# A change to a kernel

A Trainium2 kernel in raw Bass. Each change is traced through the code before it is run; then its result is given, and at the end why.

## The inputs

From the reference program:

~~~python
D_MODEL = 1024
BATCH = 1
SEQ = 256
DEPTH = 2
N_EVEN = (DEPTH + 1) // 2
N_ODD = DEPTH // 2
EPS = 1e-6
LRU_WIDTH = D_MODEL // 2
LRU_BLOCKS = 8
LRU_BLOCK = LRU_WIDTH // LRU_BLOCKS
CONV_W = 4
LRU_C = 8.0
FOX_HEADS = 8
FOX_HEAD_DIM = (D_MODEL // 2) // FOX_HEADS
FOX_WIDTH = FOX_HEADS * FOX_HEAD_DIM
Q_BLOCK = 128
EVEN_SPLITS = [LRU_WIDTH, 2 * LRU_WIDTH, 2 * LRU_WIDTH + FOX_WIDTH, 2 * LRU_WIDTH + 2 * FOX_WIDTH, 2 * LRU_WIDTH + 3 * FOX_WIDTH]
EVEN_IN = 2 * LRU_WIDTH + 3 * FOX_WIDTH + FOX_HEADS
GLA_HEADS = 4
GLA_DK = (D_MODEL // 2) // GLA_HEADS
GLA_DV = D_MODEL // GLA_HEADS
GLA_RANK = 16
GLA_TAU = 16.0
GLA_CHUNK = 64
GLA_KW = GLA_HEADS * GLA_DK
GLA_VW = GLA_HEADS * GLA_DV
ODD_SPLITS = [GLA_KW, 2 * GLA_KW, 2 * GLA_KW + GLA_VW, 2 * GLA_KW + 2 * GLA_VW]
ODD_IN = 2 * GLA_KW + 2 * GLA_VW + GLA_RANK
D_FF = 2816
N_EXPERTS = 8
TOP_K = 2
D_FF_EXPERT = 3584
N_MIXERS = 4
GROUP_W = D_MODEL // N_MIXERS
HEAD_DIM = 64
FFN_RESID = 0.5
SC_WIDTH = 3
def setup_inputs(seed=0):
    out = dict(first_inputs(seed))
    for name, value in second_inputs(seed + 1).items():
        if name != "x":
            out[name + "_2"] = value
    return out
def setup_inputs(seed=0):
    import zlib
    import numpy as np
    out = dict(_drawn_inputs(seed))
    spreads = {}
    factors = {'ev_ga_b': 8.0,
     'ev_gx_b': 8.0,
     'ev_f_b': 84.68,
     'od_gate_b': 8.159,
     'rk_k_a_2': 32.498,
     'od_head_norm': 2.757}
    for name, (base, spread) in spreads.items():
        noise = np.random.default_rng([zlib.crc32(name.encode()), seed]).standard_normal(out[name].shape)
        drawn = base * np.exp(spread * noise) if base else spread * noise
        out[name] = __import__('jax').numpy.asarray(drawn.astype(out[name].dtype))
    for name, factor in factors.items():
        out[name] = (out[name] * factor).astype(out[name].dtype)
    return out
~~~

## The kernel

This version passes the check below. Parts that the changes do not touch are left out, as marked.

~~~python
import math
from contextlib import ExitStack
import concourse.bass as bass
from concourse import mybir
F32 = mybir.dt.float32
F32R = mybir.dt.float32r
ALU = mybir.AluOpType
ACT = mybir.ActivationFunctionType
AX = mybir.AxisListType
P = 128
S = 256
TT = S // P
D = 1024
KT = D // P
F_DENSE = 2816 // P
NE = 8
GW = 512
GROUPS = 3584 // GW
RING = 6
# ... lines 20 to 45 left out
def build(nc, A, out):
    ctx = ExitStack()
    with ctx:
# ... lines 49 to 76 left out
        EV_FFN = phase("ffn", tiles=F_DENSE, w1=A["ev_ffn_w1"], w3=A["ev_ffn_w3"], w2=A["ev_ffn_w2"])
        OD_PROJ = phase("proj", w=A["od_w_in"][0], cols=OD_COLS)
        OD_OUT = phase("out", w=A["od_w_out"][0])
        MOE = phase("moe", groups=NE * GROUPS, w1=A["od_exp_w1"][0], w3=A["od_exp_w3"][0], w2=A["od_exp_w2"][0])
        HY = []
        for l in range(2):
            f1 = phase("ffn", tiles=F_DENSE, w1=A["ffn1_w_gate_2"][l:l + 1],
                       w3=A["ffn1_w_up_2"][l:l + 1], w2=A["ffn1_w_down_2"][l:l + 1])
            pr = phase("proj", w=A["w_in_2"][l], cols=HY_COLS)
            ou = phase("out", w=A["w_out_2"][l], order=MIX_ORDER)
            f2 = phase("ffn", tiles=F_DENSE, w1=A["ffn2_w_gate_2"][l:l + 1],
                       w3=A["ffn2_w_up_2"][l:l + 1], w2=A["ffn2_w_down_2"][l:l + 1])
# ... lines 89 to 91 left out
        for ph in plan:
# ... lines 93 to 97 left out
        WHI = sb("whi_ring", [P, RING, 1024], F32R)
        WLO = sb("wlo_ring", [P, RING, 1024], F32R)
        XHI = sb("xhi", [P, KT, S], F32R)
        XLO = sb("xlo", [P, KT, S], F32R)
# ... lines 102 to 139 left out
        BANKS = ctx.enter_context(nc.psum_tensor("bank", [P, 8, 512], F32))
        BANK = [BANKS[:, i, :] for i in range(8)]
# ... lines 142 to 145 left out
        names = """hi_ready lo_ready chunk_used bank_free silu_ready hidhi_made
        hid_ready h_ready y_ready ssq_ready root_of_ssq y_ssq y_gained y_mean root_of_y diag_ready tp_ready xhi_ready x_ready ident_ready first_tp first_ready consts_ready cols_tp cols_ready
        loads_done gbc_used dve_order act_order pool_order router_ready msk_ready pos_mm flag_ready
        hng_ready hnh_ready hnl_ready psel_ready first_gath xgh_ready xgl_ready m_silu m_hid m_tp m_hidhi m_hidlo
        aux_mm aux_free yeh_ready yel_ready last_comb d_silu d_hid d_tp d_hidhi d_hidlo
# ... lines 151 to 232 left out
        RTP = [nc.alloc_sbuf_tensor_at(f"rt{part}", [P, KT, NE], F32R, offset=ARENA_AT + 4 * (c.at + i * KT * NE))
               for i, part in enumerate(("hi", "lo"))]
# ... lines 235 to 270 left out
        N_GROUPS = NE * GROUPS
        def m_chunk(G, i):
            return MOE["c0"] + (i if G == 0 else 12 * G - 4 + i)
# ... lines 274 to 307 left out
        G, YSQ = c(2, S), c(2, S)
# ... lines 309 to 324 left out
        def wait(eng, name, n):
            if not isinstance(n, int) or n > 0:
                eng.wait_ge(s[name], n)
        @block.sync
        def _(sp):
            def load(c_, slot, src):
                if not isinstance(c_, int) or c_ >= RING:
                    sp.wait_ge(s["lo_ready"], c_ - RING + 1)
                sp.dma_start(RAW[:, slot, :].rearrange("p (k n) -> p k n", k=src.shape[1]) if src.shape[1] * src.shape[2] == 1024
                             else RAW[:, slot, 0:src.shape[1] * src.shape[2]].rearrange("p (k n) -> p k n", k=src.shape[1]),
                             src).then_inc(raw_full[slot], 16)
            def columns(w, at_, n):
                return w[:, bass.ds(at_, n)].rearrange("(k p) n -> p k n", p=P)
            def rows(w, at_):
                return w[bass.ds(at_, P), :].rearrange("p (k n) -> p k n", k=1)
            sp.dma_start(FIRST_ROWS, vec(A["norm_mix"][0])).then_inc(first_loaded, 16)
            for t in range(TT):
                sp.dma_start(H[:, t, :], A["x"][0, t * P:(t + 1) * P, :]).then_inc(x_loaded[t], 16)
            for ph in plan:
                c0 = ph["c0"]
                if ph["kind"] == "proj":
                    for _, n, pieces in ph["units"]:
                        for i, x, k0, kn in pieces:
                            load(c0 + i, (c0 + i) % RING, columns(ph["w"][k0 * P:(k0 + kn) * P, :], x, n))
                elif ph["kind"] == "out":
                    for i, kt in enumerate(ph.get("order", range(KT))):
                        load(c0 + i, (c0 + i) % RING, rows(ph["w"], kt * P))
                elif ph["kind"] == "moe":
# ... lines 353 to 361 stand in the diff
                            e, g = divmod(G - 1, GROUPS)
                            for j in range(4):
                                c_ = m_chunk(G, (8 if G < N_GROUPS else 0) + j)
                                load(c_, c_ % RING, rows(ph["w2"][e], g * GW + j * P))
                else:
                    F = ph["tiles"]
                    w1, w3 = ph["w1"].rearrange("e k n -> e k n"), ph["w3"]
                    w2 = ph["w2"].rearrange("e f n -> (e f) n")
                    def w13(e, j, c_, slot):
                        for w in (w1, w3):
                            load(c_, slot % RING, columns(w[e], j * P, P))
                            c_, slot = c_ + 1, slot + 1
                    w13(0, 0, c0, c0)
                    w13(0, 1, c0 + 2, c0 + 2)
                    load(c0 + 4, (c0 + 4) % RING, rows(w2, 0))
                    with sp.Fori(1, F // 2) as i:
                        b = c0 + 6 * i - 1
                        w13(0, 2 * i, b, c0 + 5)
                        load(b + 2, (c0 + 7) % RING, rows(w2, (2 * i - 1) * P))
                        w13(0, 2 * i + 1, b + 3, c0 + 8)
                        load(b + 5, (c0 + 10) % RING, rows(w2, (2 * i) * P))
                    load(c0 + 3 * F - 1, (c0 + 3 * F - 1) % RING, rows(w2, (F - 1) * P))
            sp.wait_ge(s["h_ready"], 2 * 11)
            sp.dma_start(out[0].rearrange("(t p) d -> p t d", p=P), H[:, :, :]).then_inc(s["out_done"], 16)
            sp.wait_ge(s["out_done"], 16)
        gbc_list = [A["norm_ffn"][1], A["norm_final"]]
# ... lines 388 to 392 left out
        def _(pool):
# ... lines 394 to 433 left out
            for lv in range(6):
                half = 1 << lv
                nb = P // (2 * half)
# ... lines 437 to 439 left out
                select(part, ALU.is_ge, 0.0, [[-2 * half, nb], [0, half]], 0, 1)
                select(part, ALU.is_ge, 0.0, [[2 * half, nb], [0, half]], half - 1, -1)
            nc.gpsimd.iota(IOTA[:, :], [[1, P]], base=0, channel_multiplier=0,
                           allow_small_or_imprecise_dtypes=True).then_inc(s["consts_ready"], 1)
            for i, g in enumerate(gbc_list):
# ... lines 445 to 482 left out
        def _(pe):
# ... lines 484 to 492 left out
            def unit(ph, u, lo=0, hi=KT, banks=None):
                row, n, pieces = ph["units"][u]
                q = ph["q0"] + u
                if lo == 0:
                    wait(pe, "bank_free", q if banks else q - 1)
                for i, _, k0, kn in pieces:
                    c_ = ph["c0"] + i
                    wh, wl = (w[:, c_ % RING, 0:kn * n].rearrange("p (k n) -> p k n", k=kn) for w in (WHI, WLO))
                    for kt in range(max(k0, lo), min(k0 + kn, hi)):
                        kk = kt - k0
                        if kk == 0:
                            wait(pe, "lo_ready", c_ + 1)
                        x_wait(u == 0, kt)
                        for t in range(TT if row else 1):
                            for a, (w, x) in enumerate(((wh, XHI), (wh, XLO), (wl, XHI))):
                                st, sp_ = (kt == 0 and a == 0), (kt == KT - 1 and a == 2)
                                if row:
                                    last = mm(banks[t] if banks else row_bank(q, n, t), x[:, kt, t * P:(t + 1) * P], w[:, kk, :],
                                              start=st and (n > 256 or t == 0), stop=sp_, skip_group_check=True)
                                else:
                                    last = mm(BANK[q % 2][0:n, 0:S], w[:, kk, :], x[:, kt, :],
                                              start=st, stop=sp_)
                        if kk == kn - 1:
                            last.then_inc(s["chunk_used"], 1)
            def up(c_, slot, q, qb, first, n):
                wait(pe, "bank_free", q - 1)
                for half in range(2):
                    wait(pe, "lo_ready", c_ + half + 1)
                    wh, wl = wslot((slot + half) % RING, KT)
                    for kt in range(KT):
                        if first and half == 0:
                            pe.wait_ge(s["x_ready"], nxt("x_ready"))
                        xh, xl = XHI[:, kt, :], XLO[:, kt, :]
                        for a, (w, x) in enumerate(((wh, xh), (wh, xl), (wl, xh))):
                            last = mm(BANK[qb][:, half * S:half * S + n], w[:, kt, :], x,
                                      start=(kt == 0 and a == 0), stop=(kt == KT - 1 and a == 2))
                    last.then_inc(s["chunk_used"], 1)
            def down(c_, slot, t_, b, banks, start=False, stop=False):
                wait(pe, "lo_ready", c_ + 1)
                wait(pe, "hid_ready", t_ + 1)
                wh, wl = WHI[:, slot % RING, :], WLO[:, slot % RING, :]
                for t, pair in enumerate(banks):
                    for a, (x, w) in enumerate(((HIDHI, wh), (HIDHI, wl), (HIDLO, wh))):
                        for h in range(2):
                            last = mm(pair[h][:, :], x[:, b, t * P:(t + 1) * P], w[:, h * 512:(h + 1) * 512],
                                      start=(start and a == 0), stop=(stop and a == 2), skip_group_check=True)
                    if stop and t < TT - 1:
                        last.then_inc(s["y_ready"], 1)
                last.then_inc(s["chunk_used"], 1)
            def ffn(ph, m=0, T=None, first=True, n=S, banks=YB, start=True):
                T = T or ph["tiles"]
                cs, qs, ts = ph["c0"], ph["q0"], ph["t0"]
                c_, q, t_ = cs + 6 * m, qs + 2 * m, ts + 2 * m
                up(c_, cs, q, qs % 2, first, n)
                up(c_ + 2, cs + 2, q + 1, (qs + 1) % 2, False, n)
                down(c_ + 4, cs + 4, t_, ts % 2, banks, start=start)
                with pe.Fori(0, T // 2 - 1) as i:
                    c_, q, t_ = cs + 6 * m + 6 * i, qs + 2 * m + 2 * i, ts + 2 * m + 2 * i
                    up(c_ + 5, cs + 5, q + 2, qs % 2, False, n)
                    down(c_ + 7, cs + 7, t_ + 1, (ts + 1) % 2, banks)
                    up(c_ + 8, cs + 8, q + 3, (qs + 1) % 2, False, n)
                    down(c_ + 10, cs + 10, t_ + 2, ts % 2, banks)
                c_, t_ = cs + 6 * m, ts + 2 * m
                down(c_ + 3 * T - 1, cs + 3 * T - 1, t_ + T - 1, (ts + T - 1) % 2, banks, stop=True)
            def halves(c_):
                return (WHI[:, c_ % RING, :].rearrange("p (k n) -> p k n", k=2),
                        WLO[:, c_ % RING, :].rearrange("p (k n) -> p k n", k=2))
            def moe_dense():
                def up(c_, slot, prior):
                    if not (isinstance(prior, int) and prior == 0):
                        pe.wait_ge(s["d_hidlo"], 2 * prior)
                    for i in range(8):
# ... lines 565 to 575 stand in the diff
                    for j in range(4):
                        pe.wait_ge(s["lo_ready"], c_ + j + 1)
                        wh, wl = WHI[:, (slot + j) % RING, :], WLO[:, (slot + j) % RING, :]
                        for t in range(TT):
                            for a, (x, w) in enumerate(((DHIDHI, wh), (DHIDHI, wl), (DHIDLO, wh))):
                                for h in range(2):
                                    last = mm(YB[t][h][:, :], x[:, t, j * P:(j + 1) * P], w[:, h * 512:(h + 1) * 512],
                                              start=(start and j == 0 and a == 0), stop=(stop and j == 3 and a == 2),
                                              skip_group_check=True)
                        last.then_inc(s["chunk_used"], 1)
                def turn_hidden(n):
                    pe.wait_ge(s["d_hid"], 2 * n + 2)
                    for t in range(TT):
                        for j in range(4):
                            last = tr(BANK[t][:, j * P:(j + 1) * P], DHID[:, t, j * P:(j + 1) * P], IDENT[:, :])
                        last.then_inc(s["d_tp"], 1)
                for t in range(TT):
                    for last in turn_t(t):
                        if t == TT - 1:
                            last.then_inc(s["m_tp"], 1)
                pe.wait_ge(s["xgl_ready"], KT)
                for G in range(GROUPS):
                    up(m_chunk(G, 0), m_chunk(G, 0), G)
                    if G:
                        pe.wait_ge(s["d_hidlo"], 2 * G)
                        down(m_chunk(G, 8), m_chunk(G, 8), start=(G == 1))
                    turn_hidden(G)
                with pe.Fori(1, NE) as e:
                    for g in range(GROUPS):
                        slot = MOE["c0"] - 4 + 12 * g
                        c_ = slot + 12 * GROUPS * e
                        up(c_, slot, GROUPS * e + g)
                        down(c_ + 8, slot + 8)
                        turn_hidden(GROUPS * e + g)
                pe.wait_ge(s["d_hidlo"], 2 * N_GROUPS)
                down(m_chunk(N_GROUPS, 0), m_chunk(N_GROUPS, 0), stop=True)
            def moe_sparse():
                naux = [0]
                def gather_pair(bank, p, u):
                    src, part = (HNH, HNL)[u // 4], u % 4
                    for q in range(2):
                        kt = 2 * part + q
                        for t in range(TT):
                            last = mm(bank[:, q * S:(q + 1) * S], src[:, t, kt * P:(kt + 1) * P],
                                      PSEL[:, t, 2 * p:2 * p + 2, :].rearrange("p a b -> p (a b)"),
                                      start=(t == 0), stop=(t == TT - 1))
                    return last
                def combine(bank, e, t, h):
                    hs = slice(h * 512, (h + 1) * 512)
                    chosen = PSELT[:, e, t * P:(t + 1) * P]
                    mm(bank[:, :], chosen, YEH[:, hs], start=True, stop=False)
                    return mm(bank[:, :], chosen, YEL[:, hs], start=False, stop=True)
                def aux(G, half):
                    e, g = divmod(G, GROUPS)
                    u = 2 * (g - 1) + half
                    if g in (1, 2) and e == 0:
                        wait(pe, "aux_free", naux[0])
                        for el in range(2):
                            for t in range(TT):
                                last = tr(BANK[7][:, (2 * el + t) * P:(2 * el + t + 1) * P],
                                          PSEL[:, t, 2 * u + el, :].bitcast(F32), IDENT[:, :])
                    elif g in (1, 2):
                        pe.wait_ge(s["aux_free"], naux[0])
                        pe.wait_ge(s["yel_ready"], 2 * e)
                        last = combine(BANK[7], e - 1, u // 2, u % 2)
                    elif g >= 3 and e % 2 == 1 and e < NE - 1:
                        pe.wait_ge(s["aux_free"], naux[0])
                        last = gather_pair(BANK[7], (e + 1) // 2, u - 4)
                    else:
# ... lines 645 to 673 stand in the diff
                    for j in range(4):
                        last = tr(BANK[6][:, j * P:(j + 1) * P], HIDG[:, j * P:(j + 1) * P], IDENT[:, :])
                    last.then_inc(s["m_tp"], 1)
                def down_group(G, first):
                    e, g = divmod(G, GROUPS)
                    pe.wait_ge(s["m_hidlo"], G + 1)
                    if g == 0:
                        wait(pe, "yel_ready", 2 * e)
                    for j in range(4):
                        c_ = first + j
                        pe.wait_ge(s["lo_ready"], c_ + 1)
                        wh, wl = WHI[:, c_ % RING, :], WLO[:, c_ % RING, :]
                        for a, (x, w) in enumerate(((HIDGHI, wh), (HIDGHI, wl), (HIDGLO, wh))):
                            for h in range(2):
                                last = mm(BANK[4 + h][:, :], x[:, j * P:(j + 1) * P], w[:, h * 512:(h + 1) * 512],
                                          start=(g == 0 and j == 0 and a == 0),
                                          stop=(g == GROUPS - 1 and j == 3 and a == 2))
                        last.then_inc(s["chunk_used"], 1)
                pe.wait_ge(s["psel_ready"], 1)
                pe.wait_ge(s["hnh_ready"], TT)
                for u in range(8):
                    if u == 4:
# ... lines 696 to 705 stand in the diff
                down_group(N_GROUPS - 1, m_chunk(N_GROUPS, 0))
                pe.wait_ge(s["yel_ready"], 2 * NE)
                for t in range(TT):
                    for h in range(2):
                        combine(BANK[2 * t + h], NE - 1, t, h).then_inc(s["last_comb"], 1)
            def turn_t(t):
                for b in range(4):
                    for j in range(2):
                        kt = 2 * b + j
                        last = mm(BANK[4 + b][:, (2 * j + t) * P:(2 * j + t + 1) * P],
                                  H[:, t, kt * P:(kt + 1) * P], DIAG[:, t, :], start=True, stop=True)
                    yield last
            def keep_busy(bank, n):
                for _ in range(n):
                    mm(BANK[bank][:, 0:P], IDENT[:, :], IDENT[:, :], start=True, stop=True)
            def turn_norm(after_experts=False):
                bank = 1 if after_experts else 3
                if not after_experts:
                    keep_busy(bank, 10)
                for _ in range(2 if after_experts else 1):
                    pe.wait_ge(s["h_ready"], nxt("h_ready", 2) - 1)
                    keep_busy(bank, 5)
                    pe.wait_ge(s["ssq_ready"], nxt("ssq_ready", 2) - 1)
                    keep_busy(bank, 4)
                turn_tiles()
# ... lines 731 to 736 left out
            def even_mixer(pr, ou):
# ... lines 738 to 779 left out
                def out_part(kt, t):
                    c_ = ou["c0"] + kt
                    if t == 0:
                        wait(pe, "lo_ready", c_ + 1)
                        pe.wait_ge(s["x_ready"], x_at + kt + 1)
                    wh, wl = WHI[:, c_ % RING, :], WLO[:, c_ % RING, :]
                    for a, (x, w) in enumerate(((XHI, wh), (XHI, wl), (XLO, wh))):
# ... lines 787 to 789 left out
                    if t == TT - 1:
                        last.then_inc(s["chunk_used"], 1)
                    elif kt == KT - 1:
                        last.then_inc(s["y_ready"], 1)
                def scores(v):
                    h, t = v // 2, v % 2
                    o, n = 64 * (h % 2), (t + 1) * P
                    wait(pe, "logit_ready", v - 1)
                    wait(pe, "bank_free", pr["q0"] + 12 + 2 * (h // 2))
# ... lines 799 to 802 left out
                def turn_probs(v):
                    t = v % 2
                    pe.wait_ge(s["prob_ready"], v + 1)
                    wait(pe, "probt_copied", v - 1 if v <= 8 else v)
                    bank = BANK[4 + t] if v < 8 else BANK[1]
                    for b in range(t + 1):
                        last = tr(bank[:, b * P:(b + 1) * P], PR[:, t, b * P:(b + 1) * P], IDENT[:, :])
                    last.then_inc(s["probt_ready"], 1)
                def values(v):
# ... lines 812 to 816 left out
                    bank = BANK[6 + h // 2] if v < 8 else BANK[0]
                    for b in range(t + 1):
                        last = mm(bank[o:o + 64, t * P:(t + 1) * P], V[:, b, h * 64:(h + 1) * 64],
                                  PT[:, t, b, :], start=(b == 0), stop=(b == t))
                    last.then_inc(s["pv_ready"], 1)
                    if v % 4 == 3:
                        pe.wait_ge(s["pv_in"], v // 2)
                        for k in range(v - 3, v + 1):
                            o = 64 * (k // 2 % 2)
                            last = mm(bank[o:o + 64, S + k % 2 * P:S + (k % 2 + 1) * P],
# ... lines 827 to 852 left out
            def odd_mixer(pr, ou):
# ... lines 854 to 928 left out
                for kt in range(KT):
# ... lines 930 to 934 left out
                    wait(pe, "lo_ready", c_ + 1)
                    pe.wait_ge(s["x_ready"], x_at + kt + 1)
                    wh, wl = WHI[:, c_ % RING, :], WLO[:, c_ % RING, :]
                    for t in range(TT):
                        for a, (x, w) in enumerate(((XHI, wh), (XHI, wl), (XLO, wh))):
# ... lines 940 to 944 left out
                    last.then_inc(s["chunk_used"], 1)
            def router():
                for kt in range(KT):
                    pe.wait_ge(s["x_ready"], nxt("x_ready"))
                    for a, (w, x) in enumerate(((0, XHI), (1, XHI), (0, XLO))):
# ... lines 950 to 963 left out
            def hybrid(l, pr, ou):
# ... lines 965 to 970 left out
                def spread(bank, r):
                    for t in R(TT):
                        for h in R(4):
                            o, i, _, _ = heads(h)
                            last = mm(bank[o:o + 64, i * S + t * P:i * S + (t + 1) * P],
# ... lines 976 to 985 left out
                for j, (a, b) in enumerate(((0, 32), (32, 64), (64, 128))):
# ... lines 987 to 1112 left out
                for n in R(1, 3):
                    t, ts = chunk(n)
                    for h in R(4):
                        o, i, _, hc = heads(h)
                        last = mm(BANK[(4, 7)[n - 1]][o:o + 64, i * 64:(i + 1) * 64],
                                  UW[ts, t, h, 64:P], RB[ts, t, hc], start=True, stop=True)
                last.then_inc(s["phi_psi_mm"], 1)
                for h in R(4):
                    o, i, _, hc = heads(h)
                    for n in R(3):
                        t, ts = chunk(n)
                        dst = state_at(n, h)
                        mm(dst, RB[ts, t, hc], UW[ts, t, h, 0:64], start=(n < 2 and i == 0), stop=False,
                           skip_group_check=True)
                        last = mm(dst, RK[ts, t, hc], RV[ts, t, hc], start=False, stop=True, skip_group_check=True)
# ... lines 1128 to 1159 left out
                for n in R(1, 4):
                    for h in R(4):
                        o, i, _, _ = heads(h)
                        ts = slice(n * 64, (n + 1) * 64)
                        last = mm(BANK[3][o:o + 64, i * S + n * 64:i * S + (n + 1) * 64], STS[o:o + 64, n - 1, i, :],
                                  G[o:o + 64, i, ts], start=False, stop=True, skip_group_check=True)
# ... lines 1166 to 1172 left out
                for pos, kt in enumerate(MIX_ORDER):
# ... lines 1174 to 1191 left out
                    wait(pe, "lo_ready", c_ + 1)
                    pe.wait_ge(s["mix_ready"], 5 * l + (1, 1, 2, 2, 3, 3, 4, 5)[pos])
                    wh, wl = WHI[:, c_ % RING, :], WLO[:, c_ % RING, :]
                    for t in R(TT):
                        for a, (x, w) in enumerate(((XHI, wh), (XHI, wl), (XLO, wh))):
# ... lines 1197 to 1202 left out
                    last.then_inc(s["chunk_used"], 1)
# ... lines 1204 to 1235 left out
        def _(act):
# ... lines 1237 to 1240 left out
            def split_hi(c_, slot, n=1024):
                if isinstance(c_, int):
                    act.wait_ge(raw_full[slot], 16 * (c_ // RING + 1))
                    wait(act, "chunk_used", c_ - RING + 1)
# ... lines 1245 to 1267 left out
            def ffn(ph, m=0, T=None, n=S):
                T = T or ph["tiles"]
                cs, qs = ph["c0"], ph["q0"]
                def split(k, m_):
# ... lines 1272 to 1274 left out
                    act.wait_ge(s["chunk_used"], cs + k - RING + 1 + 6 * m_)
                    split_hi(None, (cs + k) % RING)
                def silu(t_, m_):
                    act.wait_ge(s["chunk_used"], cs + (3 * t_ + 1 if t_ else 2) + 6 * m_)
# ... lines 1279 to 1299 left out
            def moe_dense():
                def silus(n, used):
                    act.wait_ge(s["chunk_used"], used)
# ... lines 1303 to 1311 left out
                for b in range(4):
                    act.wait_ge(s["m_tp"], b + 1)
                    for j in range(2):
                        kt = 2 * b + j
                        af(XHI[:, kt, :], BANK[4 + b][:, j * S:(j + 1) * S], ACT.Copy, scale=col("norm_ffn1", kt))\
                            .then_inc(s["xgh_ready"], 1)
                top[0] = MOE["c0"] + LEAD
                for G in range(GROUPS):
                    for i in range(12 if G else 8):
                        ahead(m_chunk(G, i))
                        if i == 7:
                            silus(G, m_chunk(G, 7) + 1)
                    turned(G)
                with act.Fori(1, NE) as e:
                    for g in range(GROUPS):
                        first = MOE["c0"] - 4 + 12 * g
                        n = GROUPS * e + g
                        for i in range(12):
                            c_ = first + i + LEAD
                            act.wait_ge(raw_full[c_ % RING], 16 * (c_ // RING + 1) + 16 * (12 * GROUPS // RING) * e)
                            act.wait_ge(s["chunk_used"], c_ - RING + 1 + 12 * GROUPS * e)
                            split_hi(None, c_ % RING)
                            if i == 7:
                                silus(n, first + 8 + 12 * GROUPS * e)
                        turned(n)
                top[0] = m_chunk(N_GROUPS, 0) + LEAD
                for i in range(4):
                    ahead(m_chunk(N_GROUPS, i))
            def moe_sparse():
                naux = [0]
                def aux(G, half):
                    e, g = divmod(G, GROUPS)
                    u = 2 * (g - 1) + half
                    if g in (1, 2):
                        naux[0] += 1
                        if e == 0:
                            act.wait_ge(s["aux_mm"], naux[0])
                            nc.scalar.copy(PSELT[:, 2 * u:2 * u + 2, :],
                                           BANK[7][:, :].rearrange("p (e n) -> p e n", e=2)).then_inc(s["aux_free"], 1)
                    elif g >= 3 and e % 2 == 1 and e < NE - 1:
                        naux[0] += 1
                        if u < 8:
                            act.wait_ge(s["aux_mm"], naux[0])
                            nc.scalar.copy(XG[((e + 1) // 2) % 2][0][:, 2 * (u - 4):2 * (u - 4) + 2, :],
                                           BANK[7][:, :].rearrange("p (k n) -> p k n", k=2))\
                                .then_inc(s["aux_free"], 1)
                def hidden_hi(G):
                    act.wait_ge(s["m_tp"], G + 1)
                    nc.scalar.copy(HIDGHI, BANK[6][:, :]).then_inc(s["m_hidhi"], 1)
# ... lines 1361 to 1374 stand in the diff
                        nc.scalar.copy(YEH[:, h * 512:(h + 1) * 512], BANK[4 + h][:, :]).then_inc(s["yeh_ready"], 1)
                top[0] = MOE["c0"] + LEAD
                for u in range(4):
                    act.wait_ge(s["first_gath"], u + 1)
                    nc.scalar.copy(XG[0][0][:, 2 * u:2 * u + 2, :],
                                   BANK[u][:, :].rearrange("p (k n) -> p k n", k=2)).then_inc(s["xgh_ready"], 1)
                end = MOE["c0"] + 12 * N_GROUPS + LEAD
                for G in range(N_GROUPS):
                    for i in range(12 if G else 8):
                        ahead(m_chunk(G, i), LEAD, end)
                        group(G, i)
                    if G and G % GROUPS == 0:
                        expert_out(G // GROUPS - 1, m_chunk(G, 11) + 1)
                hidden_hi(N_GROUPS - 1)
                for i in range(4):
                    ahead(m_chunk(N_GROUPS, i), LEAD, end)
                expert_out(NE - 1, m_chunk(N_GROUPS, 3) + 1)
            def post(ph):
                for t in range(TT):
                    if t < TT - 1:
                        act.wait_ge(s["y_ready"], ph["y"])
                    else:
                        act.wait_ge(s["chunk_used"], last_chunk(ph) + 1)
                    for h in range(2):
                        if h:
                            act.wait_ge(s["y_gained"], nxt("y_gained", 2) - 1)
# ... lines 1401 to 1405 left out
            def even_mixer(pr, ou):
                c0, q0, oc = pr["c0"], pr["q0"], ou["c0"]
                def evict(u, dst, func, scale=1.0):
                    act.wait_ge(s["chunk_used"], c0 + u + 4)
# ... lines 1410 to 1413 left out
                act.wait_ge(s["chunk_used"], c0 + 5)
# ... lines 1415 to 1450 left out
                def copy(v):
                    t = v % 2
                    act.wait_ge(s["probt_ready"], v + 1)
                    wait(act, "pv_ready", v - 1)
                    bank = BANK[4 + t] if v < 8 else BANK[1]
                    nc.scalar.copy(PT[:, t, 0:t + 1, :], bank[:, 0:(t + 1) * P].rearrange("p (b q) -> p b q", b=t + 1))\
                        .then_inc(s["probt_copied"], 1)
                def exps(v):
                    n = (v % 2 + 1) * P
                    act.wait_ge(s["logit_ready"], v + 1)
                    wait(act, "probt_ready", v - 1)
# ... lines 1462 to 1465 left out
                for v in range(16):
# ... lines 1467 to 1479 left out
                    if v == 7:
                        act.wait_ge(s["chunk_used"], c0 + 21)
# ... lines 1482 to 1502 left out
            def odd_mixer(pr, ou):
                c0, q0, oc = pr["c0"], pr["q0"], ou["c0"]
                def evict(u, dst):
                    act.wait_ge(s["chunk_used"], c0 + u + 1)
                    act.wait_ge(s["bank_free"], q0 + u)
                    nc.scalar.copy(dst, BANK[(q0 + u) % 2][:, 0:S]).then_inc(s["bank_free"], 1)
                def evict_rows(u, banks, dst, func=ACT.Copy):
                    act.wait_ge(s["chunk_used"], c0 + 4 * u - 23)
# ... lines 1511 to 1588 left out
            def hybrid(l, pr, ou):
# ... lines 1590 to 1593 left out
                def evict(u, dst, func=ACT.Copy):
                    act.wait_ge(s["chunk_used"], last_of(u) + 1)
# ... lines 1596 to 1644 left out
                for lv in R(1, 6):
# ... lines 1646 to 1649 left out
                    if lv == 3:
                        act.wait_ge(s["chunk_used"], last_of(11) + 1)
# ... lines 1652 to 1671 left out
                act.wait_ge(s["chunk_used"], last_of(19) + 1)
# ... lines 1673 to 1735 left out
        def _(dve):
# ... lines 1737 to 1744 left out
            def split_lo(slot, n=1024):
                V_.tensor_tensor(WLO[:, slot, 0:n], RAW[:, slot, 0:n], WHI[:, slot, 0:n].bitcast(F32), ALU.subtract)\
                    .then_inc(s["lo_ready"], 1)
# ... lines 1748 to 1772 left out
            def inverse_root(root, at, half, whole):
# ... lines 1774 to 1776 left out
                link(V_.tensor_scalar(c_, h, -half, whole, ALU.mult, ALU.add))
# ... lines 1778 to 1795 left out
            def ffn(ph, m=0, T=None, n=S):
                T = T or ph["tiles"]
                cs, qs, ts = ph["c0"], ph["q0"], ph["t0"]
# ... lines 1799 to 1803 left out
                def hidden(j, m_):
                    qb, b, t_ = (qs + j) % 2, (ts + j) % 2, ts + j + 2 * m_
# ... lines 1806 to 1830 left out
            def moe_dense():
                def hidden(n, gate):
                    for t in range(TT):
                        dve.wait_ge(s["d_silu"], 2 * n + t + 1)
                        V_.scalar_tensor_tensor(DHID[:, t, :], DSIL[:, t, :], gate(t), BANK[2 + t][:, :], ALU.mult,
# ... lines 1836 to 1841 left out
                for kt in range(KT):
                    dve.wait_ge(s["xgh_ready"], 2 * (kt // 2) + 2)
                    V_.scalar_tensor_tensor(XLO[:, kt, :], BANK[4 + kt // 2][:, (kt % 2) * S:(kt % 2 + 1) * S],
                                            col("norm_ffn1", kt), XHI[:, kt, :].bitcast(F32), ALU.mult, ALU.subtract)\
                        .then_inc(s["xgl_ready"], 1)
                top[0] = MOE["c0"] + LEAD
                for G in range(GROUPS):
                    for i in range(12 if G else 8):
                        ahead(m_chunk(G, i))
# ... lines 1851 to 1853 left out
                with dve.Fori(1, NE) as e:
                    for g in range(GROUPS):
                        first = MOE["c0"] - 4 + 12 * g
                        n = GROUPS * e + g
                        for i in range(12):
                            c_ = first + i + LEAD
                            dve.wait_ge(s["hi_ready"], c_ + 1 + 12 * GROUPS * e)
# ... lines 1861 to 1864 left out
                top[0] = m_chunk(N_GROUPS, 0) + LEAD
                for i in range(4):
                    ahead(m_chunk(N_GROUPS, i))
                residual(MOE)
            def moe_sparse():
                naux = [0]
                for u in range(4):
                    dve.wait_ge(s["first_gath"], u + 5)
                    V_.tensor_copy(XG[0][1][:, 2 * u:2 * u + 2, :],
                                   BANK[4 + u][:, :].rearrange("p (k n) -> p k n", k=2)).then_inc(s["xgl_ready"], 1)
                def add_expert(bank, e, t, h):
                    hs = slice(h * 512, (h + 1) * 512)
                    return V_.scalar_tensor_tensor(H[:, t, hs], bank[:, :], GATES[:, t, e:e + 1], H[:, t, hs],
                                                   ALU.mult, ALU.add)
                def aux(G, half):
                    e, g = divmod(G, GROUPS)
                    u = 2 * (g - 1) + half
                    if g in (1, 2):
                        naux[0] += 1
                        if e:
                            dve.wait_ge(s["aux_mm"], naux[0])
                            add_expert(BANK[7], e - 1, u // 2, u % 2).then_inc(s["aux_free"], 1)
                    elif g >= 3 and e % 2 == 1 and e < NE - 1:
                        naux[0] += 1
                        if u >= 8:
                            dve.wait_ge(s["aux_mm"], naux[0])
                            V_.tensor_copy(XG[((e + 1) // 2) % 2][1][:, 2 * (u - 8):2 * (u - 8) + 2, :],
                                           BANK[7][:, :].rearrange("p (k n) -> p k n", k=2))\
                                .then_inc(s["aux_free"], 1)
                def hidden_lo(G):
                    dve.wait_ge(s["m_hidhi"], G + 1)
                    V_.tensor_tensor(HIDGLO, BANK[6][:, :], HIDGHI.bitcast(F32), ALU.subtract)\
                        .then_inc(s["m_hidlo"], 1)
                def group(G, i):
                    if i == 1:
                        aux(G, 0)
                    if i == 3 and G:
# ... lines 1902 to 1908 stand in the diff
                def expert_out(e):
                    for h in range(2):
                        dve.wait_ge(s["yeh_ready"], 2 * e + h + 1)
                        V_.tensor_tensor(YEL[:, h * 512:(h + 1) * 512], BANK[4 + h][:, :],
                                         YEH[:, h * 512:(h + 1) * 512].bitcast(F32), ALU.subtract)\
                            .then_inc(s["yel_ready"], 1)
                top[0] = MOE["c0"] + LEAD
                end = MOE["c0"] + 12 * N_GROUPS + LEAD
                for G in range(N_GROUPS):
                    for i in range(12 if G else 8):
                        ahead(m_chunk(G, i), LEAD, end)
                        group(G, i)
                    if G and G % GROUPS == 0:
                        expert_out(G // GROUPS - 1)
                hidden_lo(N_GROUPS - 1)
                for i in range(4):
                    ahead(m_chunk(N_GROUPS, i), LEAD, end)
                expert_out(NE - 1)
                for t in range(TT):
                    for h in range(2):
                        dve.wait_ge(s["last_comb"], 2 * t + h + 1)
                        last = add_expert(BANK[2 * t + h], NE - 1, t, h)
                    last.then_inc(s["h_ready"], 1)
            def y_wait(ph, t):
                if ph["kind"] != "moe" and t < TT - 1:
                    dve.wait_ge(s["y_ready"], ph["y"])
                else:
                    dve.wait_ge(s["chunk_used"], last_chunk(ph) + 1)
# ... lines 1937 to 1978 left out
            def even_mixer(pr, ou):
                c0, q0, oc = pr["c0"], pr["q0"], ou["c0"]
                def evict(u, dst):
                    ahead(c0 + u + 3)
                    dve.wait_ge(s["chunk_used"], c0 + u + 4)
# ... lines 1984 to 1986 left out
                dve.wait_ge(s["chunk_used"], c0 + 1)
# ... lines 1988 to 2047 left out
                def logits(v):
# ... lines 2049 to 2051 left out
                    wait(dve, "prob_ready", v - 1)
# ... lines 2053 to 2059 left out
                def scaled(p):
                    dve.wait_ge(s["recx_mm"], p + 1)
                    bank = BANK[(6, 7, 0, 0)[p]]
                    link(V_.tensor_copy(PVS[:, p, :], bank[:, S:2 * S]))
                    V_.tensor_tensor(PVS[:, p, :], PVS[:, p, :], bank[:, 0:S], ALU.mult).then_inc(s["pv_in"], 1)
# ... lines 2065 to 2112 left out
            def odd_mixer(pr, ou):
                c0, q0, oc = pr["c0"], pr["q0"], ou["c0"]
                ahead(c0)
                dve.wait_ge(s["chunk_used"], c0 + 1)
# ... lines 2117 to 2161 left out
                for n in range(3):
                    dve.wait_ge(s["upd_ready"], n + 1)
                    wait(dve, "state_ready", n)
# ... lines 2165 to 2274 left out
            def hybrid(l, pr, ou):
# ... lines 2276 to 2279 left out
                def used(u):
                    dve.wait_ge(s["chunk_used"], last_of(u) + 1)
# ... lines 2282 to 2330 left out
                def pair(dst, mask, n):
# ... lines 2332 to 2341 left out
                pair(LT, STRICT64, 0)
# ... lines 2343 to 2347 left out
                pair(AK, STRICT64, 2)
# ... lines 2349 to 2357 left out
                pair(BR, UPPER64, 4)
                dve.wait_ge(s["kk_in"], 2 * l + 2)
                pair(KR, UPPER64, 6)
# ... lines 2361 to 2587 left out
def kernel(**inputs):
# ... lines 2589 to 2599 left out
    for i, (shape, dtype) in enumerate(_OUTS):
# ... lines 2601 to 2606 left out
~~~

## The check

Each version is built for the chip and then run in the instruction-level simulator with its race detector on. The run must end, and the outputs must be finite and agree with the reference within bounds. A version can fail by a data race, a semaphore race, a deadlock, NaN or inf, wrong values, a read of memory that it has not written, or a refusal by the build. The simulator fills memory that was never written with NaN and refuses most reads of bytes that still belong to an earlier tile.

## Change 1, to the kernel above

~~~diff
--- before.py
+++ after.py
@@ -353,9 +353,9 @@
                     for G in range(N_GROUPS + 1):
                         e, g = divmod(G, GROUPS)
                         if G < N_GROUPS:
-                            for a, w in enumerate((ph["w1"], ph["w3"])):
-                                for j in range(4):
-                                    c_ = m_chunk(G, 4 * a + j)
+                            for j in range(4):
+                                for a, w in enumerate((ph["w1"], ph["w3"])):
+                                    c_ = m_chunk(G, 2 * j + a)
                                     src = w[e][2 * j * P:(2 * j + 2) * P, g * GW:(g + 1) * GW]
                                     load(c_, c_ % RING, src.rearrange("(k p) n -> p k n", p=P))
                         if G > 0:
@@ -565,11 +565,11 @@
                         pe.wait_ge(s["lo_ready"], c_ + i + 1)
                         wh, wl = halves(slot + i)
                         for kk in range(2):
-                            kt = 2 * (i % 4) + kk
+                            kt = 2 * (i // 2) + kk
                             for t in range(TT):
                                 ts = slice(t * P, (t + 1) * P)
                                 for a, (x, w) in enumerate(((XHI, wh), (XHI, wl), (XLO, wh))):
-                                    last = mm(BANK[2 * (i // 4) + t][:, :], x[:, kt, ts], w[:, kk, :],
+                                    last = mm(BANK[2 * (i % 2) + t][:, :], x[:, kt, ts], w[:, kk, :],
                                               start=(kt == 0 and a == 0), stop=(kt == KT - 1 and a == 2))
                         last.then_inc(s["chunk_used"], 1)
                 def down(c_, slot, start=False, stop=False):
@@ -645,29 +645,29 @@
                         return
                     last.then_inc(s["aux_mm"], 1)
                     naux[0] += 1
-                def up_half(G, half):
+                def up_quarter(G, j):
                     e = G // GROUPS
                     xh, xl = XG[(e // 2) % 2]
                     slots = slice((e % 2) * P, (e % 2 + 1) * P)
-                    wait(pe, ("m_silu", "m_hid")[half], G - 1)
-                    if G and G % (2 * GROUPS) == 0 and half == 0:
-                        pe.wait_ge(s["aux_free"], naux[0])
-                    bank = BANK[2 * (G % 2) + half]
-                    for j in range(4):
-                        c_ = m_chunk(G, 4 * half + j)
-                        if G == 0 and half == 0:
-                            pe.wait_ge(s["xgh_ready"], j + 1)
-                            pe.wait_ge(s["xgl_ready"], j + 1)
-                        pe.wait_ge(s["lo_ready"], c_ + 1)
-                        wh, wl = halves(c_)
-                        for kk in range(2):
-                            kt = 2 * j + kk
-                            for a, (x, w) in enumerate(((xh, wh), (xh, wl), (xl, wh))):
-                                last = mm(bank[:, :], x[:, kt, slots], w[:, kk, :],
-                                          start=(kt == 0 and a == 0), stop=(kt == KT - 1 and a == 2))
-                        last.then_inc(s["chunk_used"], 1)
-                        if j == 1:
-                            aux(G, half)
+                    if j == 0:
+                        wait(pe, "m_hid", G - 1)
+                        if G and G % (2 * GROUPS) == 0:
+                            pe.wait_ge(s["aux_free"], naux[0])
+                    if G == 0:
+                        pe.wait_ge(s["xgh_ready"], j + 1)
+                        pe.wait_ge(s["xgl_ready"], j + 1)
+                    pair = BANK[2 * (G % 2)], BANK[2 * (G % 2) + 1]
+                    c_ = m_chunk(G, 2 * j)
+                    pe.wait_ge(s["lo_ready"], c_ + 2)
+                    (w1h, w1l), (w3h, w3l) = halves(c_), halves(c_ + 1)
+                    for kk in range(2):
+                        kt = 2 * j + kk
+                        for a, (x, w1, w3) in enumerate(((xh, w1h, w3h), (xh, w1l, w3l), (xl, w1h, w3h))):
+                            st, sp_ = (kt == 0 and a == 0), (kt == KT - 1 and a == 2)
+                            gate = mm(pair[0][:, :], x[:, kt, slots], w1[:, kk, :], start=st, stop=sp_)
+                            up_ = mm(pair[1][:, :], x[:, kt, slots], w3[:, kk, :], start=st, stop=sp_)
+                    gate.then_inc(s["chunk_used"], 1)
+                    up_.then_inc(s["chunk_used"], 1)
                 def turn_hidden(G):
                     pe.wait_ge(s["m_hid"], G + 1)
                     wait(pe, "m_hidlo", G)
@@ -696,10 +696,14 @@
                         pe.wait_ge(s["hnl_ready"], TT)
                     gather_pair(BANK[u], 0, u).then_inc(s["first_gath"], 1)
                 for G in range(N_GROUPS):
-                    up_half(G, 0)
+                    up_quarter(G, 0)
+                    aux(G, 0)
+                    up_quarter(G, 1)
                     if G:
                         turn_hidden(G - 1)
-                    up_half(G, 1)
+                    up_quarter(G, 2)
+                    aux(G, 1)
+                    up_quarter(G, 3)
                     if G:
                         down_group(G - 1, m_chunk(G, 8))
                 turn_hidden(N_GROUPS - 1)
@@ -1361,14 +1365,14 @@
                 def group(G, i):
                     if i == 1:
                         aux(G, 0)
-                    if i == 3:
-                        act.wait_ge(s["chunk_used"], m_chunk(G, 3) + 1)
+                    if i == 3 and G:
+                        hidden_hi(G - 1)
+                    if i == 5:
+                        aux(G, 1)
+                    if i == 7:
+                        act.wait_ge(s["chunk_used"], m_chunk(G, 7) + 1)
                         wait(act, "m_hid", G)
                         af(SILG, BANK[2 * (G % 2)][:, :], ACT.Silu).then_inc(s["m_silu"], 1)
-                        if G:
-                            hidden_hi(G - 1)
-                    if i == 5:
-                        aux(G, 1)
                 def expert_out(e, used):
                     act.wait_ge(s["chunk_used"], used)
                     for h in range(2):
@@ -1902,7 +1906,7 @@
                         hidden_lo(G - 1)
                     if i == 5:
                         aux(G, 1)
-                    if i == 7:
+                    if i == (8 if G else 7):
                         dve.wait_ge(s["m_silu"], G + 1)
                         dve.wait_ge(s["chunk_used"], m_chunk(G, 7) + 1)
                         V_.tensor_tensor(HIDG, SILG, BANK[2 * (G % 2) + 1][:, :], ALU.mult).then_inc(s["m_hid"], 1)
~~~

### Trace

1. The hunks in order.
 - Sync queue, MoE loads: the w1 and w3 chunks change from four-and-four to alternating, with `m_chunk(G, 2 * j + a)`.
 - `moe_dense.up`: kt pair `i // 2`, bank `2 * (i % 2) + t`, banks 0 to 3.
 - `moe_sparse`, PE: `up_half` becomes `up_quarter`. It touches both banks `2*(G%2)` and `2*(G%2)+1`, `lo_ready` c_+2, `xgh_ready`/`xgl_ready`, `m_hid`, `aux_free` and two `chunk_used` increments.
 - PE main loop: quarters interleaved with `aux` and `turn_hidden`.
 - ACT `group`: `hidden_hi(G - 1)` at i=3 without the chunk wait, and SILG at i=7 after `m_chunk(G, 7) + 1`.
 - DVE `group`: HIDG at i=8 for G>0, at i=7 for G=0.

2. Load order. With j outer and a inner, c_ runs 0,1,2,...,7 past `m_chunk(G, 0)`, so the stream stays consecutive and slots `c_ % RING` advance by one. The source rows `2*j*P:(2*j+2)*P` go to chunks 2j (w1) and 2j+1 (w3). For G=1 the numbers are c0+8 to c0+15, then w2 of G=0 at `m_chunk(1, 8)` = c0+16. Both consumers must read an even chunk as w1 and an odd one as w3.

3. Dense consumer. i=0: kt 0,1 with w1 into banks 0,1. i=1: kt 0,1 with w3 into banks 2,3. i=7: kt 6,7 with w3 into banks 2,3. `start` is true at kt=0 for i=0 and i=1 and `stop` at kt=7 for i=6 and i=7, once for each bank. Each t has its own bank, so no `first_mm` clears a neighbour's bits.

4. Are banks 2,3 free at i=1, when they used to be written from i=4? The entry wait is `d_hidlo` 2*prior. The residue of the previous hidden follows its transposes, and those follow `pe.wait_ge(s["d_hid"], 2 * n + 2)`, so DVE has finished reading `BANK[2 + t]`. For prior 0, `pe.wait_ge(s["xgl_ready"], KT)` precedes and the turned tiles sit in banks 4 to 7. What last read banks 2,3 before the phase is in left-out lines. ACT's silu waits on the last up chunk, and all eight chunks still end there. No fault is visible in the dense path.

5. Sparse arithmetic. At j=2, c_ is `m_chunk(G, 4)`, kt is 4,5, w1 comes from `halves(c_)` and w3 from `halves(c_ + 1)`. This matches the loads. The two accumulation groups are open together but in different banks, so each `first_mm` clears only its own bank. The increments on the last gate and up matmuls come after every use of their chunk, and matmuls complete in program order.

6. Bank reuse for a middle trip, G=9: banks 2,3, last read for G=7. The wait is `m_hid` 8, meaning HIDG for G=7 is done. DVE read bank 3 there after `m_silu` 8, the increment of ACT's read of bank 2. Both banks are covered. The last trip, G=55, waits for 54 and uses the same pair; it closes likewise.

7. First trips. Before G=0, `gather_pair(BANK[u], 0, u)` fills all eight banks. ACT reads banks 0 to 3 one at a time: `act.wait_ge(s["first_gath"], u + 1)`, copy from `BANK[u]`, `xgh_ready` +1. DVE reads banks 4 to 7 and increments `xgl_ready`. Bank 0 is free at `xgh_ready` 1, and bank 1 only at `xgh_ready` 2.

8. What does PE hold when it first writes bank 1? At G=0, j=0, `wait(pe, "m_hid", -1)` does nothing. The phase waits are `pe.wait_ge(s["xgh_ready"], j + 1)` = 1 and `xgl_ready` 1. Then `pair = BANK[0], BANK[1]`, and the second matmul, `up_ = mm(pair[1][:, :], ...)` with start true, writes bank 1. ACT's u=1 copy may still be waiting or reading. The deleted version wrote only bank 0 in this stretch and had waited for `xgh_ready` 4 before touching bank 1.

9. Can another edge close it?
 - `xgl_ready` 1 means DVE copied bank 4 after `first_gath` 5. That orders PE gathers before DVE, and says nothing about ACT's second copy.
 - `hnl_ready`, waited at u=4, concerns the normalised rows and is not posted by this copy.
 - `lo_ready` c0+2 needs chunks c0 and c0+1 split. ACT starts this phase with `top[0] = MOE["c0"] + LEAD`, placed before the copies, so chunks below that lead are split earlier. LEAD's value is left out. With a lead of at least two, the wait carries no order from the u=1 copy; a smaller lead would make chunk c0+1 come after the copies.
 - No PE wait for `xgh_ready` 2 occurs before j=1.

 With a lead of at least two, the ACT read of bank 1 and the PE write of bank 1 are unordered. The Trainium skill's PSUM page says that a TensorE write and a ScalarE read on one bank and quadrant at once raise a collision, and asks for a semaphore by bank. Should ACT be late, XG kt 2,3 would also take overwritten data.

10. G=1 uses banks 2,3. By then j=3 of G=0 waited for `xgh_ready` 4, so those are free. The fault is confined to bank 1 at the first quarter.

11. Deadlock check of the new order. At G, PE does q0, aux0, q1, turn_hidden(G-1), q2, aux1, q3. ACT at i=3 waits `m_tp` G, which needs q1 (chunks 2,3, already split by i=3) and `m_hid` G. DVE posted that in the previous trip, at i=8 or i=7. ACT at i=7 needs chunk 7 used, and all up chunks are split by then. DVE at i=8 first wants `hi_ready` for chunk 8+LEAD. ACT reaches that after its SILG, which needs only HIDG of G-1. No cycle appears for a lead within the ring.

12. HIDG and HIDGHI. The HIDG write waits for chunk 7 used, later in PE order than the transposes of G-1. HIDGHI is written after `m_tp` G, and those transposes follow `down_group(G - 2)` in PE order. SILG waits `m_hid` G. All three are ordered. Aux counts on PE, ACT and DVE still advance in step, two per aux group in the same order.

13. Weighing. The layout, ring order and steady-state banks hold. The one fault is the first w3 matmul at G=0, j=0 into BANK[1], guarded only for BANK[0]. It depends on the sparse path being taken and on a lead of two or more, both outside the printed lines but likely. The race detector would meet it before any wrong value reaches the output. The forecast is a data race on bank 1 between PE and ACT.

Verdict before the run: it fails with a data race (chance of passing: 10 in 100).

### Result

The version failed with a data race.

~~~text
PsumBankConflict: PSUM bank conflict (core 0): PE WRITE(bank) and the earlier Activation READ(bank) both use PSUM bank 1, partitions 0-31, and nothing orders them: the earlier instruction is Activation instruction #321 and engine PE is only synchronized with Activation instructions through #320.
Prior Instruction I-17065 : ACT TensorCopy wait:S[first_gath]>=2 out=[dt.float32r@xg0hi_51_set+512:[[2048, 128], [1, 512]]] in=[dt.float32@bank_set+512:[[4096, 128], [1, 512]]]  update:S[xgh_ready]++1
Current Instruction I-6786 :  PE Matmult out=[dt.float32@bank_set+512:[[4096, 128], [1, 512]]] in=[dt.float32r@whi_ring_set+3072:[[6144, 128], [1, 512]], dt.float32r@xg0hi_51_set:[[2048, 128], [1, 128]]] start_tensor_calc=True stop_tensor_calc=False tile_size=(128, 128) tile_position=(0, 0) 
~~~

## Trying a fix

Steps 7 to 9 found this fault. The message's PE write is the first w3 matmul into `BANK[1]`; its earlier read is ACT's u=1 copy, `first_gath` >= 2, instruction #321. PE must hold `xgh_ready` 2 there; the later quarters already cover banks 2 and 3.

~~~diff
--- before.py
+++ after.py
@@ -655,5 +655,5 @@
                             pe.wait_ge(s["aux_free"], naux[0])
                     if G == 0:
-                        pe.wait_ge(s["xgh_ready"], j + 1)
+                        pe.wait_ge(s["xgh_ready"], max(j + 1, 2))
                         pe.wait_ge(s["xgl_ready"], j + 1)
                     pair = BANK[2 * (G % 2)], BANK[2 * (G % 2) + 1]
~~~

At G=0 the waits become 2, 2, 3, 4, so ACT's copies of banks 0 and 1 precede both first matmuls. No deadlock is added: both gathers are issued before the group loop, and ACT's four copies wait only for `first_gath`. Banks 4 to 7 are covered by `xgl_ready` 4 at j=3, before their next PE writes at G=1. What remains is a hidden second fault in the new order or in left-out lines; none appears in the printed ones. Chance of passing: 90 in 100.

The patched version passed the check.

The pass confirms the patch: both first matmuls now follow ACT's copies of banks 0 and 1. It cures the fault and keeps the new order. The first w1 matmul now also waits for ACT's second copy, though of `xgh_ready` it needs only 1; a wait for 2 placed before the first `up_` would avoid that. The patched version was not run on a chip, and no run tested the dense hunk alone.

## Why change 1 failed

The deciding rule is the check's: a PE write to a PSUM bank needs an order after another engine's earlier read of it. The deleted version's first half wrote only `BANK[0]`, and its `j == 3` trip waited for 4 before bank 1. The Trainium skill's PSUM page says an overlapping TensorE write and ScalarE read in one bank and quadrant raise an error and can spoil data.

The trace in hindsight. Steps 8 and 9 decided it, and both hold. The result settles two doubts of steps 9 and 13: `lo_ready` gives no edge from the second copy, despite the left-out LEAD, and the sparse path is built and reached. Steps 9, 11 and 13 leaned on LEAD. The patched version leaves the order examined in step 11 in place and passes, so no deadlock showed under this check. Step 11 says that SILG needs only HIDG of G-1; by the code it also waits for chunk 7 used, as the same step says earlier. Step 4 left the earlier readers of banks 2 and 3 in the dense path open. Nothing printed shows that the run took that path, so the pass does not settle it.

To carry over. When matmul order changes so that a PSUM bank is written earlier, recount for each bank, at the first trip as well as the later ones, which other engine's earlier access the existing waits cover; a wait that rose with the loop index may have guarded the later bank only through its last value.
